# Layer-0 modulation columns moved from matmuls to Vector dot products during the q/k and v projections, with a new pool layout and earlier attention prefetch

A Trainium2 kernel in Tile, reviewed for correctness before it was run.

## The reference

~~~python
import math
import jax, jax.numpy as jnp
from jax import lax
import numpy as np
D_MODEL = 1024
BATCH = 1
SEQ = 128
DEPTH = 2
DEC_BATCH = 1
DEC_SEQ = 1024
PAST_LEN = 128
GRID_W = 64
N_MIXERS = 2
N_ATTN_LAYERS = (DEPTH + 1) // 2
N_HYENA_LAYERS = DEPTH // 2
N_HEADS = 8
HEAD_DIM = D_MODEL // N_HEADS // 2
V_DIM = 2 * HEAD_DIM
ROPE_PAIRS = HEAD_DIM // 4
ROPE_BASE = 10000.0
Q_BLOCK = 128
FILT_BANDS = 16
FILT_EMB = 1 + 2 * FILT_BANDS
FILT_ORDER = 64
FILT_TARGET = 1e-2
FILT_FAST_PCT = 0.3
FILT_SLOW_PCT = 1.5
FILT_EPS = 1e-6
D_FF = -(-8 * D_MODEL // (3 * 256)) * 256
EPS = 1e-6
SUBLN_EPS = 1e-5
kernel_name = "diffattn_hyena_hybrid_dit_step"
def rmsnorm(x, g, eps=EPS):
    xf = x.astype(jnp.float32)
    y = xf * lax.rsqrt(jnp.mean(xf * xf, axis=-1, keepdims=True) + eps)
    return (y * g.astype(jnp.float32)).astype(x.dtype)
def adaln(cvec, w, b):
    m = jax.nn.silu(cvec) @ w + b
    return jnp.split(m, 6, axis=-1)
def modulate(h, shift, scale):
    return h * (1.0 + scale) + shift
def swiglu(h, w_gu, w_down):
    g, u = jnp.split(h @ w_gu, 2, axis=-1)
    return (jax.nn.silu(g) * u) @ w_down
def axial_rope(L):
    rows = L // GRID_W
    r, col = jnp.meshgrid(jnp.arange(rows, dtype=jnp.float32), jnp.arange(GRID_W, dtype=jnp.float32), indexing="ij")
    inv = ROPE_BASE ** (-jnp.arange(ROPE_PAIRS, dtype=jnp.float32) / ROPE_PAIRS)
    ang = jnp.stack([r.reshape(-1)[:, None] * inv, col.reshape(-1)[:, None] * inv], axis=1)
    return jnp.cos(ang), jnp.sin(ang)
def apply_rope(x, cos, sin):
    xs = x.reshape(x.shape[:-1] + (2, 2, ROPE_PAIRS))
    x1, x2 = xs[..., 0, :], xs[..., 1, :]
    c = cos[:, None, None].astype(x.dtype)
    s = sin[:, None, None].astype(x.dtype)
    out = jnp.stack([x1 * c - x2 * s, x2 * c + x1 * s], axis=-2)
    return out.reshape(x.shape)
def diff_qkv(h, w_qkv):
    B, L, _ = h.shape
    q, k, v = jnp.split(h @ w_qkv, 3, axis=-1)
    return (q.reshape(B, L, N_HEADS, 2, HEAD_DIM),
            k.reshape(B, L, N_HEADS, 2, HEAD_DIM),
            v.reshape(B, L, N_HEADS, V_DIM))
def diff_lambda(lam_params, layer_idx):
    lp = lam_params.astype(jnp.float32)
    lam_init = 0.8 - 0.6 * math.exp(-0.3 * layer_idx)
    lam = jnp.exp(jnp.sum(lp[0] * lp[1])) - jnp.exp(jnp.sum(lp[2] * lp[3])) + lam_init
    return lam, lam_init
def diff_attend(q, k, v, lam):
    B, Lq = q.shape[:2]
    nblk = Lq // Q_BLOCK
    scale = HEAD_DIM ** -0.5
    qb = q.reshape(B, nblk, Q_BLOCK, N_HEADS, 2, HEAD_DIM).transpose(1, 0, 2, 3, 4, 5)
    def block(qi):
        s = jnp.einsum("bqhpd,bkhpd->bhpqk", qi, k, preferred_element_type=jnp.float32) * scale
        p = jax.nn.softmax(s, axis=-1)
        a = p[:, :, 0] - lam * p[:, :, 1]
        return jnp.einsum("bhqk,bkhe->bqhe", a.astype(v.dtype), v)
    o = lax.map(block, qb)
    return o.transpose(1, 0, 2, 3, 4).reshape(B, Lq, N_HEADS, V_DIM)
def diff_out(o, subln_g, lam_init, w_o):
    o = rmsnorm(o, subln_g, SUBLN_EPS) * (1.0 - lam_init)
    B, L = o.shape[:2]
    return o.reshape(B, L, N_HEADS * V_DIM) @ w_o
def implicit_filter(L, w1, b1, w2, b2, w3, b3, freq):
    f32 = jnp.float32
    pos = jnp.arange(L, dtype=f32)
    t = pos / max(L - 1, 1)
    w = 2.0 * math.pi * pos / L
    bands = jnp.linspace(1e-4, FILT_BANDS - 1, FILT_BANDS, dtype=f32)
    z = jnp.concatenate([t[:, None], jnp.cos(w[:, None] * bands), -jnp.sin(w[:, None] * bands)], axis=-1)
    fr = freq.astype(f32)
    hdn = jnp.sin(fr * (z @ w1.astype(f32) + b1.astype(f32)))
    hdn = jnp.sin(fr * (hdn @ w2.astype(f32) + b2.astype(f32)))
    h = (hdn @ w3.astype(f32) + b3.astype(f32)).reshape(L, 2, D_MODEL)
    deltas = jnp.abs(jnp.linspace(math.log(FILT_TARGET) / FILT_SLOW_PCT,
                                  math.log(FILT_TARGET) / FILT_FAST_PCT, D_MODEL, dtype=f32))
    h = h * jnp.exp(-t[:, None, None] * deltas)
    return h / (jnp.sum(jnp.abs(h), axis=(0, 1), keepdims=True) + FILT_EPS)
def bidir_fftconv(v, filt):
    B, L, D = v.shape
    n = 2 * L
    h_f, h_b = filt[:, 0], filt[:, 1]
    kk = jnp.concatenate([h_f, jnp.zeros((1, D), filt.dtype), h_b[:0:-1]], axis=0)
    vf = jnp.fft.rfft(v.astype(jnp.float32), n=n, axis=1)
    kf = jnp.fft.rfft(kk, n=n, axis=0)
    return jnp.fft.irfft(vf * kf[None], n=n, axis=1)[:, :L]
def hyena(h, w_in, b_in, conv_w, conv_b, fw1, fb1, fw2, fb2, fw3, fb3, freq, skip, w_out, b_out):
    B, L, D = h.shape
    u = h @ w_in + b_in
    up = jnp.pad(u, ((0, 0), (1, 1), (0, 0)))
    u = up[:, :-2] * conv_w[0] + up[:, 1:-1] * conv_w[1] + up[:, 2:] * conv_w[2] + conv_b
    x0, x1, v = jnp.split(u, 3, axis=-1)
    filt = implicit_filter(L, fw1, fb1, fw2, fb2, fw3, fb3, freq)
    v = v * x1
    y = bidir_fftconv(v, filt).astype(h.dtype) + v * skip
    return (y * x0) @ w_out + b_out
def setup_inputs(seed: int = 0) -> dict:
    key = jax.random.key(seed)
    ks = jax.random.split(key, 40)
    f32 = jnp.float32
    def nrm(i, shape, scale=1.0):
        return jax.random.normal(ks[i], shape, f32) * scale
    D = D_MODEL
    NA, NH = N_ATTN_LAYERS, N_HYENA_LAYERS
    return {
        "x_prompt": nrm(0, (BATCH, SEQ, D)),
        "x_sample": nrm(1, (DEC_BATCH, DEC_SEQ, D)),
        "cache_k": nrm(2, (DEC_BATCH, NA, PAST_LEN, N_HEADS, 2, HEAD_DIM)),
        "cache_v": nrm(3, (DEC_BATCH, NA, PAST_LEN, N_HEADS, V_DIM)),
        "c": nrm(4, (DEC_BATCH, D)),
        "c_ctx": nrm(5, (D,)),
        "ada_w": nrm(6, (DEPTH, D, 6 * D), 0.5 * D ** -0.5),
        "ada_b": nrm(7, (DEPTH, 6 * D), 0.01),
        "norm1_g": 1.0 + nrm(8, (DEPTH, D), 0.01),
        "norm2_g": 1.0 + nrm(9, (DEPTH, D), 0.01),
        "attn_w_qkv": nrm(10, (NA, D, 3 * D), D ** -0.5),
        "attn_lambda": nrm(11, (NA, 4, HEAD_DIM), 0.1),
        "attn_subln_g": 1.0 + nrm(12, (NA, V_DIM), 0.01),
        "attn_w_o": nrm(13, (NA, D, D), D ** -0.5),
        "hy_w_in": nrm(14, (NH, D, 3 * D), D ** -0.5),
        "hy_b_in": nrm(15, (NH, 3 * D), 0.01),
        "hy_conv_w": nrm(16, (NH, 3, 3 * D), 3 ** -0.5),
        "hy_conv_b": nrm(17, (NH, 3 * D), 0.01),
        "filt_w1": nrm(18, (NH, FILT_EMB, FILT_ORDER), FILT_EMB ** -0.5),
        "filt_b1": nrm(19, (NH, FILT_ORDER), 0.1),
        "filt_w2": nrm(20, (NH, FILT_ORDER, FILT_ORDER), FILT_ORDER ** -0.5),
        "filt_b2": nrm(21, (NH, FILT_ORDER), 0.1),
        "filt_w3": nrm(22, (NH, FILT_ORDER, 2 * D), FILT_ORDER ** -0.5),
        "filt_b3": nrm(23, (NH, 2 * D), 0.1),
        "filt_freq": 1.0 + nrm(24, (NH, FILT_ORDER), 0.01),
        "hy_skip": nrm(25, (NH, D)),
        "hy_w_out": nrm(26, (NH, D, D), D ** -0.5),
        "hy_b_out": nrm(27, (NH, D), 0.01),
        "ffn_w_gu": nrm(28, (DEPTH, D, 2 * D_FF), D ** -0.5),
        "ffn_w_down": nrm(29, (DEPTH, D_FF, D), D_FF ** -0.5),
        "final_g": 1.0 + nrm(30, (D,), 0.01),
    }
def reference(x_prompt, x_sample, cache_k, cache_v, c, c_ctx, ada_w, ada_b, norm1_g, norm2_g,
              attn_w_qkv, attn_lambda, attn_subln_g, attn_w_o,
              hy_w_in, hy_b_in, hy_conv_w, hy_conv_b, filt_w1, filt_b1, filt_w2, filt_b2,
              filt_w3, filt_b3, filt_freq, hy_skip, hy_w_out, hy_b_out,
              ffn_w_gu, ffn_w_down, final_g):
    def hy_params(j):
        return (hy_w_in[j], hy_b_in[j], hy_conv_w[j], hy_conv_b[j], filt_w1[j], filt_b1[j],
                filt_w2[j], filt_b2[j], filt_w3[j], filt_b3[j], filt_freq[j], hy_skip[j],
                hy_w_out[j], hy_b_out[j])
    xp = x_prompt
    ctx_k, ctx_v = [], []
    for i in range(DEPTH):
        j = i // N_MIXERS
        sh1, sc1, g1, sh2, sc2, g2 = adaln(c_ctx, ada_w[i], ada_b[i])
        h = modulate(rmsnorm(xp, norm1_g[i]), sh1, sc1)
        if i % N_MIXERS == 0:
            lam, lam_init = diff_lambda(attn_lambda[j], i)
            q, k, v = diff_qkv(h, attn_w_qkv[j])
            out = diff_out(diff_attend(q, k, v, lam), attn_subln_g[j], lam_init, attn_w_o[j])
            ctx_k.append(k)
            ctx_v.append(v)
        else:
            out = hyena(h, *hy_params(j))
        xp = xp + g1 * out
        h = modulate(rmsnorm(xp, norm2_g[i]), sh2, sc2)
        xp = xp + g2 * swiglu(h, ffn_w_gu[i], ffn_w_down[i])
    y_prompt = rmsnorm(xp, final_g)
    new_cache_k = jnp.stack(ctx_k, axis=1)
    new_cache_v = jnp.stack(ctx_v, axis=1)
    xs = x_sample
    cos, sin = axial_rope(xs.shape[1])
    cmod = c[:, None, :]
    for i in range(DEPTH):
        j = i // N_MIXERS
        sh1, sc1, g1, sh2, sc2, g2 = adaln(cmod, ada_w[i], ada_b[i])
        h = modulate(rmsnorm(xs, norm1_g[i]), sh1, sc1)
        if i % N_MIXERS == 0:
            lam, lam_init = diff_lambda(attn_lambda[j], i)
            q, k, v = diff_qkv(h, attn_w_qkv[j])
            q = apply_rope(q, cos, sin)
            k = apply_rope(k, cos, sin)
            k_all = jnp.concatenate([cache_k[:, j].astype(k.dtype), k], axis=1)
            v_all = jnp.concatenate([cache_v[:, j].astype(v.dtype), v], axis=1)
            out = diff_out(diff_attend(q, k_all, v_all, lam), attn_subln_g[j], lam_init, attn_w_o[j])
        else:
            out = hyena(h, *hy_params(j))
        xs = xs + g1 * out
        h = modulate(rmsnorm(xs, norm2_g[i]), sh2, sc2)
        xs = xs + g2 * swiglu(h, ffn_w_gu[i], ffn_w_down[i])
    y_sample = rmsnorm(xs, final_g)
    return (y_prompt, y_sample, new_cache_k, new_cache_v)
_drawn_inputs = setup_inputs
def setup_inputs(seed=0):
    import zlib
    import numpy as np
    out = dict(_drawn_inputs(seed))
    spreads = {}
    factors = {'norm1_g': 6.027,
     'norm2_g': 8.0,
     'attn_subln_g': 21.845,
     'hy_b_in': 8.0,
     'hy_conv_b': 8.0,
     'filt_b1': 5.793,
     'filt_b2': 6.425,
     'filt_b3': 3.693,
     'filt_freq': 8.0,
     'hy_b_out': 64.0,
     'final_g': 28.635}
    for name, (base, spread) in spreads.items():
        noise = np.random.default_rng([zlib.crc32(name.encode()), seed]).standard_normal(out[name].shape)
        drawn = base * np.exp(spread * noise) if base else spread * noise
        out[name] = __import__('jax').numpy.asarray(drawn.astype(out[name].dtype))
    for name, factor in factors.items():
        out[name] = (out[name] * factor).astype(out[name].dtype)
    return out
~~~

## The kernel before

This version passed the check below.

Parts that the change does not touch are left out, as marked.

~~~python
import math
from contextlib import ExitStack
import numpy as np
import concourse.bass as bass
import concourse.tile as tile
from concourse import mybir
F32 = mybir.dt.float32
F32R = mybir.dt.float32r
AF = mybir.ActivationFunctionType
ALU = mybir.AluOpType
AX = mybir.AxisListType
ENG = mybir.EngineType
P = 128
D = 1024
KT = D // P
LS = 1024
LP = 128
NT = LS + LP
NCH = 3
CH = NT // NCH
NH = 8
DFF = 2816
HT = DFF // P
NKEY = LP + LS
EPS = 1e-6
SUBLN_EPS = 1e-5
LAM_INIT = 0.8 - 0.6 * math.exp(-0.3 * 0)
FILT_EPS = 1e-6
SWAP16 = [(i + 16) % 32 for i in range(32)]
MAGIC = 12582912.0
TWO_PI_HI = 6.28125
TWO_PI_MID = float(np.float32(2.0 * math.pi - TWO_PI_HI))
TWO_PI_LO = float(2.0 * math.pi - TWO_PI_HI - float(np.float32(2.0 * math.pi - TWO_PI_HI)))
PI_DOWN = 3.1415925
PACE = 7
LOW = "vpvpvpvp"
LO = "ppppppppvpvpvpvpvpvpvpvp"
def pieces(c):
    return [(0, CH, 0)] if c < 2 else [(0, 256, 0), (256, CH, 1)]
def shape_constants():
# ... lines 41 to 63 left out
    dec = dec.reshape(2, P, 4, KT, P).transpose(3, 1, 2, 0, 4)
    decp = np.exp((-tp_[:, None] * deltas).astype(f)).astype(f).reshape(LP, KT, P).transpose(1, 0, 2)
    out["k_decay"] = np.concatenate([dec.reshape(KT, P, 8 * P), decp], axis=2)
    k = np.arange(256)
    tm = np.arange(LS)
    ph = 2 * math.pi * ((2 * k[None, :] + 1) * tm[:, None] % 4096) / 4096
    fm = np.concatenate([np.cos(ph), -np.sin(ph)], axis=1)
    out["k_fwd"] = fm.reshape(2, P, 4, 512).transpose(1, 2, 0, 3).reshape(P, 8 * 512)
    gm = fm.T / 1024.0
    out["k_inv"] = gm.reshape(4, P, 256, 4).transpose(1, 3, 0, 2).reshape(P, 16 * 256)
    k = np.arange(128)
    tm = np.arange(LP)
    ph = 2 * math.pi * ((2 * k[None, :] + 1) * tm[:, None] % 512) / 512
    out["k_small"] = np.concatenate([np.cos(ph), -np.sin(ph), np.cos(ph).T / 128.0, -np.sin(ph).T / 128.0], axis=1)
    out["k_ident"] = np.eye(P)
    return {n: np.ascontiguousarray(v.astype(f)) for n, v in out.items()}
STEPS = [
    [(1, "load"), (0, "t2"), (-1, "skip"), (0, "m0")],
    [(0, "t3"), (0, "m1")],
    [(0, "more"), (1, "t0"), (0, "m2")],
    [(1, "t1"), (0, "m3"), (-1, "out")],
]
FIN = "pvpvvpvv"
EARLY = 4
AHEAD = (2, 3, 4, 5)
ORDER = (2, 0, 1)
ROWS_FROM = 5
HALF = NT // 2
SUB = HALF // 2
GROUPS = [4, 4, 4, 4, 2, 4]
def column_tiles(w):
    k, n = w.shape
    return w.reshape(k // P, P, n // P, P).transpose(2, 1, 0, 3).reshape(n // P, P, k)
def layout(i):
    i = {n: np.asarray(v) for n, v in i.items()}
    out = {}
    x = np.concatenate([i["x_sample"][0], i["x_prompt"][0]], axis=0)
    out["xt"] = x.T.reshape(KT, P, NT)
    ck = i["cache_k"].reshape(LP, NH, P)
    out["ckt"] = ck.transpose(1, 2, 0)
    out["cv"] = i["cache_v"].reshape(LP, NH, P).transpose(1, 0, 2)
    cols = [
        i["ada_b"], i["norm1_g"], i["norm2_g"], i["hy_b_in"], i["hy_conv_w"], i["hy_conv_b"], i["hy_skip"], i["hy_b_out"],
        i["final_g"], i["attn_subln_g"],
    ]
    out["cols"] = np.concatenate([c.reshape(-1, P) for c in cols], axis=0).T
    out["cvec"] = np.stack([i["c"].reshape(KT, P), i["c_ctx"].reshape(KT, P)], axis=1).transpose(2, 0, 1)
    out["crow"] = np.concatenate([i["c"].reshape(-1), i["c_ctx"].reshape(-1)])
    out["ada_t"] = i["ada_w"][1][:, 512 * ROWS_FROM :].T.reshape(-1, P, D)
    out["lam"] = i["attn_lambda"].reshape(-1)
    out["ada_w"] = i["ada_w"].reshape(2, 4, 2, P, 12, 512).transpose(0, 4, 1, 3, 2, 5).reshape(2, 12, 4, P, 1024)
    out["w_qk"] = column_tiles(i["attn_w_qkv"][0][:, : 2 * D])
    out["w_v"] = i["attn_w_qkv"][0][:, 2 * D :].reshape(2, 4, P, 4, 256).transpose(3, 0, 2, 1, 4).reshape(8, P, 1024)
    out["w_o"] = column_tiles(i["attn_w_o"][0])
    out["w_in"] = column_tiles(i["hy_w_in"][0])
    out["w_out"] = column_tiles(i["hy_w_out"][0])
    out["w_gu"] = np.stack([column_tiles(w) for w in i["ffn_w_gu"]])
    wd, parts, at = i["ffn_w_down"].reshape(2, HT, P, D), [], 0
    for m in GROUPS:
        n = 1024 // m
        parts.append(wd[:, at : at + m].reshape(2, m, P, D // n, n).transpose(0, 3, 2, 1, 4).reshape(2, D // n, P, 1024))
        at += m
    out["w_down"] = np.concatenate(parts, axis=1)
    out["fw1"] = i["filt_w1"][0]
    out["fw2"] = i["filt_w2"][0]
    w3 = np.concatenate([i["filt_w3"][0], i["filt_b3"]], axis=0)
    out["fw3"] = w3.reshape(65, 2, KT, P).transpose(2, 0, 1, 3)
    out["fvec"] = np.concatenate([i["filt_b1"], i["filt_b2"], i["filt_freq"]], axis=0).T
    return {n: np.ascontiguousarray(v) for n, v in out.items()}
class Net:
    def __init__(self, nc, tc, ins, outs):
        self.nc, self.tc, self.i, self.o = nc, tc, ins, outs
        self.n = 0
    def tl(self, pool, shape, dt=F32, tag=None, bufs=None):
        self.n += 1
        return pool.tile(shape, dt, tag=tag, bufs=bufs, name=f"{tag}_{self.n}")
    def pool(self, name, **kw):
        return self.tc.tile_pool(name=name, bufs=1, reuse_waits="tile", **kw)
    def run(self):
        with (
            self.pool("const") as self.cp,
            self.tc.tile_pool(name="dram", bufs=1, space=bass.MemoryType.DRAM) as self.dp,
            self.pool("w") as self.wp,
        ):
            self.scratch()
            self.plan_weights()
            self.open_h(("hh", "hl"))
            with ExitStack() as stack:
                self.phases(stack)
            self.hstack.close()
    def open_h(self, tags=("hs", "hs")):
        self.hstack = ExitStack()
        self.hp = self.hstack.enter_context(self.pool("h"))
        self.htags = tags
    def htile(self, shape, dt=F32, which=0):
        return self.tl(self.hp, shape, dt, tag=self.htags[which], bufs=6 if self.htags[0] == self.htags[1] else 3)
    def hpair(self):
        return tuple(self.htile([P, KT, CH], F32R, w) for w in range(2))
    def open_mm(self):
        self.mstack = ExitStack()
        self.pp = self.mstack.enter_context(self.pool("ps2", space=bass.MemoryType.PSUM))
    def phases(self, stack):
        psum = bass.MemoryType.PSUM
        taps = ExitStack()
        with ExitStack() as side:
            self.nt = 2
            start = ExitStack()
            self.pp = start.enter_context(self.pool("ps0", space=psum))
            with self.pool("n0", side="right") as self.np_:
                self.ntp = self.np_
                self.constants()
                with self.pool("filt") as self.sp:
                    self.filters()
                with self.pool("qkv") as self.sp:
                    self.lam()
                    self.qk()
            self.np_ = side.enter_context(self.pool("n1", side="right"))
            with self.pool("atb") as self.sp:
                scores, sums = ExitStack(), ExitStack()
                self.ap = scores.enter_context(self.pool("ata"))
                self.v()
                start.close()
                self.pt = stack.enter_context(self.pool("pst", space=psum))
                self.pp = sums.enter_context(self.pool("ps1", space=psum))
                def scored():
                    sums.close()
                    self.open_mm()
                def weighed():
                    scores.close()
                    self.xp = side.enter_context(self.pool("x0", side="right"))
                    self.load_x(self.i["xt"])
                self.attention(scored, weighed)
            step = self.ffn(0, lambda: self.follow(1, 0))
            step()
            self.h = self.next
            self.up = taps.enter_context(self.pool("uv"))
            first = self.taps(16, 8)
            while len(self.ready) < 3:
                self.fetch()
            self.save_x(self.d_x)
            self.bstack.close()
        with taps, self.pool("tab") as self.tp:
            with self.pool("hyin") as self.sp:
                self.hyena_in(first)
            with self.pool("conv") as self.sp:
# ... lines 209 to 268 left out
    def lin(self, out, w, xh, xl, ks=range(KT)):
        for k in ks:
            self.three(out, w[0][:, k], w[1][:, k], xh[:, k], xl[:, k], k == 0, k == KT - 1)
    def constants(self):
        nc, i, cp = self.nc, self.i, self.cp
        cv = self.tl(cp, [P, KT, 2], tag="cvec")
# ... lines 275 to 300 left out
        self.den = self.tl(cp, [P, KT, 2], tag="den")
    def lam(self):
        nc, i = self.nc, self.i
        lp = self.tl(self.sp, [P, 256], tag="lp")
# ... lines 305 to 312 left out
        nc.vector.tensor_tensor(out=self.neglam, in0=ex[:, 1:2], in1=ex[:, 0:1], op=ALU.subtract)
    def ada_step(self, l, cc, raws=None, load=True):
        nc = self.nc
        ps = self.aux()
        for u in range(4):
            raw = raws[u] if raws else self.tl(self.sp, [P, 2, 512], tag="araw", bufs=2)
            if load:
                nc.sync.dma_start(raw, self.i["ada_w"][l, cc, u].rearrange("p (k c) -> p k c", k=2))
            for k in range(2):
                for g in range(4):
# ... lines 323 to 329 left out
                    )
        sb = self.tl(self.np_, [P, P], tag="ndg", bufs=2)
        nc.scalar.activation(sb, ps[:, 0:P], AF.Copy)
        pt = self.aux()
        nc.tensor.transpose(pt[:, 0:P], sb, self.ident)
        nc.vector.tensor_tensor(
            out=self.ada[l][:, 4 * cc : 4 * cc + 4],
            in0=pt[:, 0:P].rearrange("p (g r) -> p g r", g=4)[:, :, 0:2],
            in1=self.ada_b[l][:, 4 * cc : 4 * cc + 4].unsqueeze(2).to_broadcast([P, 4, 2]),
            op=ALU.add,
        )
    def row_vectors(self):
        nc = self.nc
        self.rows = self.tl(self.sp, [P, 2, D], tag="rows")
        nc.sync.dma_start(self.rows.rearrange("p g k -> p (g k)"), self.i["crow"].partition_broadcast(P))
        nc.scalar.activation(self.rows, self.rows, AF.Silu)
        self.junk = self.tl(self.sp, [P, D], tag="junk")
    def row_step(self, t):
        nc, at = self.nc, t + 4 * ROWS_FROM
        raw = self.tl(self.sp, [P, 2, 512], tag="araw", bufs=2).rearrange("p k c -> p (k c)")
        nc.sync.dma_start(raw, self.i["ada_t"][t])
        for g in range(2):
            nc.vector.scalar_tensor_tensor(
                out=self.junk,
                in0=raw,
                scalar=1.0,
                in1=self.rows[:, g],
                op0=ALU.mult,
                op1=ALU.mult,
                accum_out=self.ada[1][:, at, g : g + 1],
            )
        if t % 4 == 3:
            o = self.ada[1][:, at - 3 : at + 1]
            b = self.ada_b[1][:, at - 3 : at + 1].unsqueeze(2).to_broadcast([P, 4, 2])
            nc.vector.tensor_tensor(out=o, in0=o, in1=b, op=ALU.add)
    def scales(self, l, which):
        nc = self.nc
        o = 24 * which
        g = (self.n1, self.n2)[which][l]
        a = self.tl(self.cp, [P, KT, 2], tag=f"A{l}{which}")
        nc.vector.scalar_tensor_tensor(
            out=a,
            in0=self.ada[l][:, o + 8 : o + 16],
            scalar=1.0,
            in1=g.unsqueeze(2).to_broadcast([P, KT, 2]),
            op0=ALU.add,
            op1=ALU.mult,
        )
        return a, self.ada[l][:, o : o + 8]
    def gate(self, l, which):
        o = 24 * which
        return self.ada[l][:, o + 16 : o + 24]
    def square(self, c, k, x=None):
        nc = self.nc
        xs = self.whole(c, k) if x is None else [(x, 0, CH, 0)]
        if k == 0:
            self.acc[c] = self.tl(self.np_, [P, CH], tag="nacc", bufs=3)
            for y, s, e, _ in xs:
                nc.scalar.activation(self.acc[c][:, s:e], y, AF.Square)
# ... lines 389 to 397 left out
    fin = False
    def rstd(self, c, early=False):
        parts = self.rstd_parts(c, early)
        next(parts)
        return next(parts)
    def rstd_parts(self, c, early=False):
        nc, acc = self.nc, self.acc[c] if isinstance(self.acc[c], tuple) else [self.acc[c]]
        ps = self.aux()
# ... lines 406 to 453 left out
    def start(self):
# ... lines 455 to 474 left out
        def source(c, k):
            if c < len(xs):
                return xs[c][:, k]
            t = self.tl(self.np_, [P, CH], tag="nt", bufs=self.nt)
            nc.sync.dma_start(t, i["xt"][k][:, CH * c : CH * c + CH])
            return t
        for c in range(NCH):
            for k in range(KT):
                self.square(c, k, source(c, k))
                yield
            rs = self.rstd(c, True)
            hh, hl = self.hpair()
            self.h.append((hh, hl))
            for k in range(KT):
                t = source(c, k)
                nc.vector.tensor_tensor(out=t, in0=rs, in1=t, op=ALU.mult)
                for s, e, g in pieces(c):
                    nc.scalar.activation(t[:, s:e], t[:, s:e], AF.Identity, scale=a[:, k, g : g + 1], bias=sh[:, k, g : g + 1])
                nc.scalar.activation(hh[:, k], t, AF.Copy)
                (nc.vector if LO[8 * c + k] == "v" else nc.gpsimd).tensor_tensor(
                    out=hl[:, k], in0=t, in1=hh[:, k].bitcast(F32), op=ALU.subtract
                )
                yield
    def early_ada(self):
        order, raws = [(cc, u) for cc in range(4, 4 + EARLY) for u in range(4)], {}
        for n, (cc, u) in enumerate(order):
            if n % 3 == 0:
                slot = self.htile([P, 3, 2, 512], F32, 1)
            raws[cc, u] = slot[:, n % 3]
            self.nc.sync.dma_start(raws[cc, u], self.i["ada_w"][0, cc, u].rearrange("p (k c) -> p k c", k=2))
            if u == 3:
                self.ada_step(0, cc, [raws[cc, v] for v in range(4)], False)
                yield
    def qk(self):
        nc, i, h = self.nc, self.i, self.h
        rope = self.tl(self.sp, [P, 2, LS], tag="rope")
        nc.scalar.dma_start(rope, i["k_rope"])
        for t in range(16):
            w = self.weights()
            isk, hd = t // 8, t % 8
            for c in range(NCH):
                ps = self.mm()
                self.lin(ps[:, :CH], w, *h[c])
                n = CH if c < 2 else 256
                if c == 2:
                    pr = self.tl(self.sp, [P, P], tag="pqk", bufs=2)
                    nc.scalar.activation(pr, ps[:, 256:CH], AF.Copy)
                    nc.sync.dma_start(self.d_p[hd][isk], pr)
                    if isk:
                        nc.sync.dma_start(self.o["kt"][hd], pr)
                raw = self.tl(self.sp, [P, CH], tag="qraw", bufs=3)
                nc.scalar.activation(raw[:, :n], ps[:, :n], AF.Copy, scale=0.125 if isk == 0 else 1.0)
# ... lines 527 to 529 left out
                nc.vector.tensor_tensor(out=raw[:, :n], in0=raw[:, :n], in1=rope[:, 0, s], op=ALU.mult)
                nc.gpsimd.tensor_tensor(out=rot[:, :n], in0=rot[:, :n], in1=rope[:, 1, s], op=ALU.mult)
                nc.vector.tensor_tensor(out=raw[:, :n], in0=raw[:, :n], in1=rot[:, :n], op=ALU.add)
                hi = self.tl(self.sp, [P, CH], F32R, tag="qhi", bufs=3)
                lo = self.tl(self.sp, [P, CH], F32R, tag="qlo", bufs=3)
                self.split(hi[:, :n], lo[:, :n], raw[:, :n])
                for j, y in enumerate((hi, lo)):
                    d, off = (self.d_k, P + CH * c) if isk else (self.d_q, CH * c)
                    nc.sync.dma_start(d[hd][j][:, off : off + n], y[:, :n].bitcast(F32))
            if t % 2:
                if t // 2 < 8 - EARLY:
                    self.ada_step(0, 4 + EARLY + t // 2)
                u = t // 2
                raw = self.tl(self.sp, [P, P], tag="ckr", bufs=2)
                nc.scalar.dma_start(raw, i["ckt"][u])
                hl = self.tl(self.sp, [P, 2, P], F32R, tag="ckh", bufs=2)
                self.split(hl[:, 0], hl[:, 1], raw)
                for l in range(2):
                    nc.scalar.dma_start(self.d_k[u][l][:, 0:P], hl[:, l].bitcast(F32))
    def v(self):
        nc, h = self.nc, self.h
        self.tc.keep_in_program_order(nc.scalar.preload_act_table_set("natural_log_exp_and_others"))
        self.zp = self.tl(self.cp, [P, 2, KT], tag="zp")
        self.sp_ = self.tl(self.cp, [P, KT], tag="ssp")
        for j in range(4):
            ws = [[y.rearrange("p (a b) c -> p a (b c)", b=2) for y in w] for w in self.weights(2)]
            for n, tok in enumerate((8, 0, 1, 2, 3, 4, 5, 6, 7)):
                hh, hl = h[tok // 3]
                ts_ = slice(P * (tok % 3), P * (tok % 3) + P)
                ps = self.mm()[:, :256]
                for k in range(KT):
                    a, b = (y[:, k % 4] for y in ws[k // 4])
                    self.three(ps, hh[:, k, ts_], hl[:, k, ts_], a, b, k == 0, k == KT - 1)
                if tok < 8:
                    v = self.tl(self.sp, [P, 256], tag="at", bufs=2)
                    nc.scalar.activation(v, ps, AF.Copy)
                    nc.scalar.dma_start(self.d_v[j][P * tok : P * tok + P, :], v)
                else:
                    vp = self.tl(self.sp, [P, 256], tag="v", bufs=2)
                    nc.scalar.activation(vp, ps, AF.Copy)
                    nc.scalar.dma_start(self.o["v"][:, 256 * j : 256 * j + 256], vp)
                if n in (2, 5):
                    u = n // 3
                    self.prompt_head(2 * j + u, vp[:, P * u : P * u + P])
    def prompt_head(self, hd, v):
        nc, ap = self.nc, self.ap
        pp = self.tl(ap, [P, 2, P], tag="pr0", bufs=3)
        nc.sync.dma_start(pp, self.d_p[hd].rearrange("a p t -> p a t"))
        e = self.tl(ap, [P, 2, P], tag="pr1", bufs=2)
        zz = self.zp[:, :, hd]
        for p in range(2):
            sc = self.aux()
            r = slice(64 * p, 64 * p + 64)
            nc.tensor.matmul(sc[:, 0:P], pp[r, 0], pp[r, 1], start=True, stop=True)
            nm = self.tl(ap, [P, 1], tag="nm", bufs=4)
            nc.vector.tensor_reduce(out=nm, in_=sc[:, 0:P], axis=AX.X, op=ALU.max, negate=True)
            nc.vector.tensor_scalar(out=nm, in0=nm, scalar1=0.125, scalar2=None, op0=ALU.mult)
            nc.scalar.activation(e[:, p], sc[:, 0:P], AF.Exp, scale=0.125, bias=nm, accum_out=zz[:, p : p + 1])
        self.blend(e[:, 0], e[:, 1], zz)()
        a = e[:, 0]
        tr = self.aux()
        nc.tensor.transpose(tr[:, 0:P], a, self.ident)
        at = self.tl(ap, [P, P], tag="pr0", bufs=3)
        nc.scalar.activation(at, tr[:, 0:P], AF.Copy)
        po = self.aux()
        nc.tensor.matmul(po[:, 0:P], at, v, start=True, stop=True)
        o = self.tl(ap, [P, P], tag="pr1", bufs=2)
        nc.vector.tensor_copy(o, po[:, 0:P])
        nc.scalar.activation(at, po[:, 0:P], AF.Square, accum_out=self.sp_[:, hd : hd + 1])
        nc.scalar.dma_start(self.d_o[:, hd], o)
    def blend(self, a, b, zz, parts=()):
        nc = self.nc
# ... lines 602 to 612 left out
    def pin(self, start, engines=(ENG.PE, ENG.DVE, ENG.Activation)):
        cur = self.nc.cur_bb.bb.instructions
        last = {}
        for ins in cur[start:]:
            if isinstance(ins, mybir.BassTilePoolBoundary):
                continue
            if ins.engine in engines:
                if ins.engine in last:
                    self.tc.add_manual_dep(
                        ins,
                        last[ins.engine].name,
                        mybir.DependencyInfo(mybir.DependencyClass.NoSync, mybir.DependencyReason.DATA),
                        reason="order",
                    )
                last[ins.engine] = ins
    def attention(self, scored, weighed):
        nc, i, sp = self.nc, self.i, self.sp
        self.h = [None] * NCH
        for c in ORDER:
            self.h[c] = self.hpair()
        start = len(nc.cur_bb.bb.instructions)
        st, late, todo, done, units = {}, [], [], None, [(hd, qt) for hd in range(NH) for qt in range(8)]
        n = len(units)
        for j in range(n + 2):
            u = units[j] if j < n else None
            w = units[j - 1] if 0 < j <= n else None
            v = units[j - 2] if j > 1 else None
            if u:
                self.queries(*u, st)
                sc = [self.scores(*u, st, 0)]
            if v:
                at = self.tl(sp, [P, 9, P], tag="at", bufs=2)
                a = st.pop(("a", v))
                tr = [self.turn(a, at, 0, 4), self.turn(a, at, 4, 4)]
                for t in tr:
                    self.keep(*t)
            if u:
                self.weigh(*u, st, 0, sc[0])
# ... lines 651 to 656 left out
            if u:
                sc.append(self.scores(*u, st, 1))
            if v:
                self.keep(*self.turn(a, at, 8, 1))
# ... lines 661 to 684 left out
                nc.sync.dma_start(ob, self.d_o)
                late = self.head_out(NH, ob, self.zp, self.sp_)
        self.collect(*done, st)
        late = self.head_out(done[0], *st.pop(done[0])[2:])
        for f in [f for g in late for f in g]:
            f()
        self.pin(start)
    def head_in(self, hd, st):
        nc, i, sp = self.nc, self.i, self.sp
        kk = self.tl(self.ap, [P, 2, 2, NKEY], F32R, tag="kk", bufs=2)
        for u in range(2):
            dst = kk[64 * u : 64 * u + 64].rearrange("r l p t -> r (l p) t")
            nc.sync.dma_start(dst.bitcast(F32), self.d_k[hd].rearrange("l (p r) t -> r (l p) t", p=2))
        v = self.tl(sp, [P, 9, P], tag="v", bufs=2)
        nc.sync.dma_start(v[:, 0], i["cv"][hd])
        nc.sync.dma_start(v[:, 1:9], self.d_v[hd // 2][:, P * (hd % 2) : P * (hd % 2) + P].rearrange("(a p) e -> p a e", p=P))
        ob = self.tl(self.wp, [P, KT, P], tag="raw", bufs=2)
        zz = self.tl(sp, [P, 2, KT], tag="zz", bufs=3)
        ss = self.tl(sp, [P, KT], tag="ss", bufs=3)
        st[hd] = (kk, v, ob, zz, ss)
    def queries(self, hd, qt, st):
        nc, sp = self.nc, self.sp
        if qt == 0:
            self.head_in(hd, st)
        if qt % 2 == 0:
            q = self.tl(self.ap, [P, 2, 256], F32R, tag="qs", bufs=2)
            for l in range(2):
                src = self.d_q[hd][l].rearrange("(p r) t -> r p t", p=2)
                nc.sync.dma_start(q[64 * l : 64 * l + 64].bitcast(F32), src[:, :, P * qt : P * qt + 256])
            st["q"] = q
    def scores(self, hd, qt, st, p):
        nc, kk = self.nc, st[hd][0]
        sc = self.tl(self.pp, [P, 3, 512], tag="sc", bufs=2)
        lhs = st["q"][:, p, P * (qt % 2) : P * (qt % 2) + P]
        for c in range(3):
            ks = slice(CH * c, CH * c + CH)
            nc.tensor.matmul(sc[:, c, :CH], lhs, kk[:, 0, p, ks], start=True, stop=False)
            nc.tensor.matmul(sc[:, c, :CH], lhs, kk[:, 1, p, ks], start=False, stop=True)
        return sc[:, :, :CH]
    def weigh(self, hd, qt, st, p, sv):
        nc, sp = self.nc, self.sp
        nm = self.tl(self.ap, [P, 1], tag="nm", bufs=4)
        nc.vector.tensor_reduce(out=nm, in_=sv, axis=AX.XY, op=ALU.max, negate=True)
        e = self.tl(self.ap, [P, NKEY], tag=f"pr{p}", bufs=3 - p)
        nc.scalar.activation(
            e.rearrange("p (a b) -> p a b", a=3), sv, AF.Exp, bias=nm, accum_out=st[hd][3][:, p, qt : qt + 1]
        )
        st.setdefault(("e", (hd, qt)), []).append(e)
    def turn(self, a, at, b0, m):
        tr = self.bank()
# ... lines 735 to 737 left out
    def keep(self, dst, src):
        self.nc.scalar.activation(dst, src, AF.Copy)
    def values(self, hd, at, st):
        v, po = st[hd][1], self.bank()
        for b in range(9):
            self.nc.tensor.matmul(po[:, :P], at[:, b], v[:, b], start=b == 0, stop=b == 8)
        return po
    def collect(self, hd, qt, st):
        nc, ob, ss = self.nc, st[hd][2], st[hd][4]
        sq = self.tl(self.sp, [P, P], tag="sq", bufs=1)
        nc.scalar.activation(sq, ob[:, qt], AF.Square, accum_out=ss[:, qt : qt + 1])
    def head_out(self, hd, ob, zz, ss):
        nc, sp = self.nc, self.sp
        z2 = self.tl(sp, [P, KT], tag="z2", bufs=2)
# ... lines 752 to 793 left out
    def x(self, c, k):
# ... lines 795 to 800 left out
        return [(w[:, at + s : at + e], s, e, g) for s, e, g in pieces(2)]
    def residual(self, ps, d, c, gate, last=False):
        for x, s, e, g in self.x(c, d):
            self.nc.vector.scalar_tensor_tensor(
# ... lines 805 to 871 left out
    def side_sums(self, g, u, out=None):
        nc, tt = self.nc, self.tt
        ADD, SUB = ALU.add, ALU.subtract
# ... lines 875 to 897 left out
    def gate_up(self, l, low, bx, bt, tp, apply):
        nc, tt, pool = self.nc, self.tt, self.nc.gpsimd
        ADD, LESS, MUL = ALU.add, ALU.subtract, ALU.mult
        ops = {1: low[0], 2: low[1]}
        st = {t: {"w": {}} for t in range(HT + 1)}
        def raws(t):
            if t < HT:
                st[t]["raw"] = self.side_load(l, t)
# ... lines 906 to 994 left out
        def silu(n, ps):
            nc.scalar.activation(spot[n], ps, AF.Silu)
        def close(t, n, ps):
            tt(spot[n], ps, spot[n], MUL)
            store(t, n % 2, spot[n])
        def chain(dst, src, pre=None, lag=1, at={}):
            n = len(src)
            for j in range(n + 2 * lag):
# ... lines 1003 to 1010 left out
                if j in at:
                    at[j]()
        def rows(*ops):
            return [(t[0][:, k], t[1][:, k]) for t in ops for k in range(4)]
        chain(rows(*high), bb + ee, lambda k: apply(NCH - 1, k, rs), 1, {5: lambda: silu(0, gate), 8: lambda: close(0, 0, up)})
# ... lines 1016 to 1100 left out
    def down(self, l, after, bx, first):
# ... lines 1102 to 1115 left out
        for n, m in enumerate(GROUPS):
            last = n == len(GROUPS) - 1
            act = acts.pop(0)
            if not last:
                acts.append(load(at, GROUPS[n + 1]))
                at += GROUPS[n + 1]
            if last:
                step = after()
            per = D * m // 1024
            for us in ([0], [1, 2, 3]) if last else [[u] for u in range(per)]:
# ... lines 1126 to 1129 left out
                        for e in range(8 // per):
                            d = 8 // per * u + e
                            ps = self.mm()
                            for k in range(m):
                                self.three(ps[:, :CH], w[0][:, k, e], w[1][:, k, e], *act(c, k), k == 0, k == m - 1)
                            self.residual(ps, d, c, gate, last)
                            if last and d == 2 and c != ORDER[0]:
                                step()
                if l == 0 and n:
                    if ada < ROWS_FROM:
                        self.ada_step(1, ada)
                        ada += 1
                    for _ in range(2):
                        if rows < 4 * (12 - ROWS_FROM):
                            self.row_step(rows)
                            rows += 1
            if n == 0:
                early.close()
                bx.close()
                self.bstack = ExitStack()
                self.ntp = self.sp = self.bstack.enter_context(self.pool(f"ffn{l}", side="right"))
                if l == 0:
                    self.row_vectors()
        return step
    def tt(self, o, a, b, op, eng=None):
        (eng or self.nc.vector).tensor_tensor(out=o, in0=a, in1=b, op=op)
    def table(self, pool, src, n, tag, raw_pool, raw_tag, step, bufs=1):
        hi = self.tl(pool, [P, n], F32R, tag=tag + "h")
        lo = self.tl(pool, [P, n], F32R, tag=tag + "l")
        for o in range(0, n, step):
            raw = self.tl(raw_pool, [P, step], tag=raw_tag, bufs=bufs)
            self.nc.sync.dma_start(raw, src[:, o : o + step])
            self.split(hi[:, o : o + step], lo[:, o : o + step], raw)
        return hi, lo
    def forward_table(self, pool, raw_pool, raw_tag):
        t = self.table(pool, self.i["k_fwd"], 4096, "t", raw_pool, raw_tag, 2048, 2 if raw_tag == "filt" else 1)
        self.fwd = [t.rearrange("p (j m f) -> p j m f", j=4, m=2) for t in t]
    def sine(self, halves, vec, j):
# ... lines 1168 to 1172 left out
        b, fr = vec[:r, j : j + 1], vec[:r, 2:3]
        for k, ps in enumerate(halves):
            nc.vector.tensor_scalar(out=x[:, w * k : w * k + w], in0=ps, scalar1=b, scalar2=fr, op0=ALU.add, op1=ALU.mult)
        nc.vector.tensor_scalar(out=q, in0=x, scalar1=1.0 / (2.0 * math.pi), scalar2=MAGIC, op0=ALU.mult, op1=ALU.add)
# ... lines 1177 to 1181 left out
    def filters(self):
        nc, i, sp = self.nc, self.i, self.sp
        H, N = NT // 2, NT // 4
# ... lines 1185 to 1208 left out
        for c in cols:
            halves = []
            for r in (0, 64):
# ... lines 1212 to 1214 left out
                )
                halves.append(ps[0:64, :N])
            xs.append(self.sine(halves, vec, 1))
        for c, x in zip(cols, xs):
            for k in range(2):
                mark = nc.scalar.activation(hid[0:64, H * k + c.start : H * k + c.stop], x[:, N * k : N * k + N], AF.Sin)
        hids = [self.tl(sp, [65, NT], F32R, tag="hid" + n) for n in "hl"]
        for q in range(2):
            c = slice(H * q, H * q + H)
            nc.scalar.activation(hids[0][:, c], hid[:, c], AF.Copy)
            nc.vector.tensor_tensor(out=hids[1][:, c], in0=hid[:, c], in1=hids[0][:, c].bitcast(F32), op=ALU.subtract)
        self.forward_table(sp, sp, "filt")
        self.d_w = [self.tl(self.dp, [P, 2, P], F32, f"d_w{c}") for c in range(KT)]
        with self.tc.issue_after(mark.ins):
            w = [self.filter_weights(0), self.filter_weights(1)]
        cur = self.filter_time(0, hids, w.pop(0))
        rest, ada = self.start(), self.early_ada()
        next(rest)
        for _ in cur:
            pass
        for ct in range(KT):
            with self.tc.issue_after(mark.ins):
                for _ in range(PACE):
                    next(rest, None)
            z = self.zs
            if ct + 2 < KT:
                w.append(self.filter_weights(ct + 2))
            nxt = self.filter_time(ct + 1, hids, w.pop(0)) if ct + 1 < KT else iter(())
            next(nxt, None)
            for _ in range(AHEAD.count(ct)):
                next(ada, None)
            self.filter_spectrum(ct, 0, *z[0])
            next(nxt, None)
            self.filter_spectrum(ct, 1, *z[1])
            next(nxt, None)
        for _ in rest:
            pass
    def dft(self, out, zh, zl, cols, j):
        for m in range(2):
            a, f = 2 * j + m, [t[:, j, m, cols] for t in self.fwd]
            self.three(out, zh[:, a], zl[:, a], *f, first=m == 0, last=m == 1)
    def filter_weights(self, ct):
        nc, i, sp, tt = self.nc, self.i, self.sp, self.tt
        dec = self.tl(self.wp, [P, 8, P], tag="raw", bufs=2)
        nc.sync.dma_start(dec, i["k_decay"][ct][:, 0:LS].rearrange("p (a c) -> p a c", a=8))
        decp = self.tl(self.np_, [P, P], tag="ndg", bufs=2)
        nc.sync.dma_start(decp, i["k_decay"][ct][:, LS : LS + P])
        w3 = self.tl(sp, [65, 2, P], tag="w3", bufs=2)
# ... lines 1263 to 1271 left out
    def filter_time(self, ct, hid, w):
        nc, i, sp, tt = self.nc, self.i, self.sp, self.tt
        ADD, SUB, MUL = ALU.add, ALU.subtract, ALU.mult
# ... lines 1275 to 1318 left out
    def filter_spectrum(self, ct, part, zh, zl):
        nc, i, sp, tt = self.nc, self.i, self.sp, self.tt
        ADD, SUB = ALU.add, ALU.subtract
        main = slice(256 * part, 256 * part + 256)
        f = self.tl(sp, [P, 4, 256], tag="bf", bufs=3)
        K = self.tl(sp, [P, 4, 256], tag="bf", bufs=3)
        X = self.mm()
# ... lines 1326 to 1385 left out
    def untap(self, u, ps, c, d):
        for s, e, g in pieces(c):
            o = CH * c + 1 + 2 * g
            self.nc.scalar.activation(u[:, o + s : o + e], ps[:, s:e], AF.Identity, bias=self.b_in[:, d : d + 1])
    def store(self, dst, y, queue):
        queue.dma_start(dst[:, 0:LS], y[:, 0:LS])
        queue.dma_start(dst[:, LS:NT], y[:, LS + 2 : LS + 2 + LP])
    def spectrum(self, ct, z):
        nc, sp, tt = self.nc, self.sp, self.tt
        ADD, SUB, MUL = ALU.add, ALU.subtract, ALU.mult
        K = self.tl(sp, [P, 2, 4, 256], tag="K", bufs=1)
        nc.sync.dma_start(K, self.d_f[ct])
        K = K.rearrange("p r q f -> p q r f")
# ... lines 1399 to 1418 left out
        V = self.tl(sp, [P, 4, 2, 256], tag="cb", bufs=1)
# ... lines 1420 to 1424 left out
        Y = self.tl(sp, [P, 4, 2, 256], tag="ca", bufs=1)
        T = self.tl(sp, [P, 4, 2, 256], tag="cc", bufs=1)
# ... lines 1427 to 1435 left out
        Z = self.tl(sp, [P, 4, 2, 256], tag="cc", bufs=1)
# ... lines 1437 to 1478 left out
    def short_conv(self, c0, z, f):
        nc, sp, tt = self.nc, self.sp, self.tt
        ADD, SUB, MUL = ALU.add, ALU.subtract, ALU.mult
# ... lines 1482 to 1489 left out
        K = self.tl(sp, [P, 2, 512], tag="gt", bufs=2)
        Y = self.tl(sp, [P, 2, 512], tag="zt", bufs=1)
        T = self.tl(sp, [P, 2, 512], tag="yo", bufs=1)
# ... lines 1493 to 1521 left out
    def conv_tile(self, ct):
        nc, sp, tt = self.nc, self.sp, self.tt
        SUB, MUL = ALU.subtract, ALU.mult
# ... lines 1525 to 1592 left out
_OUTS = {"y": (NCH, P, KT, CH), "kt": (NH, P, LP), "v": (LP, D)}
def build(arrays):
    import concourse.bacc as bacc
    nc = bacc.Bacc("TRN2", target_bir_lowering=False, num_devices=1)
    ins = {
        n: nc.dram_tensor(n, a.shape, mybir.dt.from_np(a.dtype), kind="ExternalInput").ap() for n, a in arrays.items()
    }
    outs = {n: nc.dram_tensor(f"out_{n}", s, F32, kind="ExternalOutput").ap() for n, s in _OUTS.items()}
# ... lines 1601 to 1614 left out
~~~

## The change

The change takes adaLN column tiles 16 to 47 of layer 0 off the TensorEngine. Each is computed as two Vector dot products of a transposed weight tile with the broadcast silu(c) rows, 16 during the q/k projection and 16 during the v projection. The silu rows live in a new right-side pool, and the prompt-head tiles get a small temporary pool. The attention key and query tiles get a pool of their own, so that the first head's loads can start during the v projection, placed behind chosen prompt-head loads with `issue_after`.

~~~diff
--- before.py
+++ after.py
@@ -1,6 +1,6 @@
 import math
-from contextlib import ExitStack
+from contextlib import ExitStack, nullcontext
 import numpy as np
 import concourse.bass as bass
 import concourse.tile as tile
 from concourse import mybir
@@ -83,12 +83,10 @@
     [(0, "more"), (1, "t0"), (0, "m2")],
     [(1, "t1"), (0, "m3"), (-1, "out")],
 ]
 FIN = "pvpvvpvv"
-EARLY = 4
-AHEAD = (2, 3, 4, 5)
 ORDER = (2, 0, 1)
-ROWS_FROM = 5
+ROWS_FROM = (4, 5)
 HALF = NT // 2
 SUB = HALF // 2
 GROUPS = [4, 4, 4, 4, 2, 4]
 def column_tiles(w):
@@ -108,9 +106,10 @@
     ]
     out["cols"] = np.concatenate([c.reshape(-1, P) for c in cols], axis=0).T
     out["cvec"] = np.stack([i["c"].reshape(KT, P), i["c_ctx"].reshape(KT, P)], axis=1).transpose(2, 0, 1)
     out["crow"] = np.concatenate([i["c"].reshape(-1), i["c_ctx"].reshape(-1)])
-    out["ada_t"] = i["ada_w"][1][:, 512 * ROWS_FROM :].T.reshape(-1, P, D)
+    for l, n in enumerate(ROWS_FROM):
+        out[f"ada_t{l}"] = i["ada_w"][l][:, 512 * n :].T.reshape(-1, P, D)
     out["lam"] = i["attn_lambda"].reshape(-1)
     out["ada_w"] = i["ada_w"].reshape(2, 4, 2, P, 12, 512).transpose(0, 4, 1, 3, 2, 5).reshape(2, 12, 4, P, 1024)
     out["w_qk"] = column_tiles(i["attn_w_qkv"][0][:, : 2 * D])
     out["w_v"] = i["attn_w_qkv"][0][:, 2 * D :].reshape(2, 4, P, 4, 256).transpose(3, 0, 2, 1, 4).reshape(8, P, 1024)
@@ -168,22 +167,26 @@
         with ExitStack() as side:
             self.nt = 2
             start = ExitStack()
             self.pp = start.enter_context(self.pool("ps0", space=psum))
-            with self.pool("n0", side="right") as self.np_:
-                self.ntp = self.np_
-                self.constants()
-                with self.pool("filt") as self.sp:
-                    self.filters()
-                with self.pool("qkv") as self.sp:
-                    self.lam()
-                    self.qk()
-            self.np_ = side.enter_context(self.pool("n1", side="right"))
+            self.np_ = start.enter_context(self.pool("n0", side="right"))
+            self.ntp = self.np_
+            self.constants()
+            with self.pool("filt") as self.sp:
+                self.filters()
+            rows = start.enter_context(self.pool("rows", side="right"))
+            with self.pool("qkv") as self.sp:
+                self.lam()
+                self.row_vectors(rows)
+                self.qk()
             with self.pool("atb") as self.sp:
                 scores, sums = ExitStack(), ExitStack()
+                self.kp = scores.enter_context(self.pool("atk"))
+                with self.pool("atp") as self.ap:
+                    self.v()
+                start.close()
+                self.np_ = side.enter_context(self.pool("n1", side="right"))
                 self.ap = scores.enter_context(self.pool("ata"))
-                self.v()
-                start.close()
                 self.pt = stack.enter_context(self.pool("pst", space=psum))
                 self.pp = sums.enter_context(self.pool("ps1", space=psum))
                 def scored():
                     sums.close()
@@ -337,32 +340,34 @@
             in0=pt[:, 0:P].rearrange("p (g r) -> p g r", g=4)[:, :, 0:2],
             in1=self.ada_b[l][:, 4 * cc : 4 * cc + 4].unsqueeze(2).to_broadcast([P, 4, 2]),
             op=ALU.add,
         )
-    def row_vectors(self):
+    def row_vectors(self, pool):
         nc = self.nc
-        self.rows = self.tl(self.sp, [P, 2, D], tag="rows")
-        nc.sync.dma_start(self.rows.rearrange("p g k -> p (g k)"), self.i["crow"].partition_broadcast(P))
+        self.rows = self.tl(pool, [P, 2, D], tag="rows")
+        nc.scalar.dma_start(self.rows.rearrange("p g k -> p (g k)"), self.i["crow"].partition_broadcast(P))
         nc.scalar.activation(self.rows, self.rows, AF.Silu)
-        self.junk = self.tl(self.sp, [P, D], tag="junk")
-    def row_step(self, t):
-        nc, at = self.nc, t + 4 * ROWS_FROM
-        raw = self.tl(self.sp, [P, 2, 512], tag="araw", bufs=2).rearrange("p k c -> p (k c)")
-        nc.sync.dma_start(raw, self.i["ada_t"][t])
-        for g in range(2):
-            nc.vector.scalar_tensor_tensor(
-                out=self.junk,
-                in0=raw,
-                scalar=1.0,
-                in1=self.rows[:, g],
-                op0=ALU.mult,
-                op1=ALU.mult,
-                accum_out=self.ada[1][:, at, g : g + 1],
-            )
-        if t % 4 == 3:
-            o = self.ada[1][:, at - 3 : at + 1]
-            b = self.ada_b[1][:, at - 3 : at + 1].unsqueeze(2).to_broadcast([P, 4, 2])
-            nc.vector.tensor_tensor(out=o, in0=o, in1=b, op=ALU.add)
+        self.junk = self.tl(pool, [P, D], tag="junk")
+    def row_step(self, l, t, queue, pool=None):
+        nc, at, ada = self.nc, t + 4 * ROWS_FROM[l], self.ada[l]
+        raw = self.tl(pool or self.sp, [P, 2, 512], tag="araw", bufs=2).rearrange("p k c -> p (k c)")
+        queue.dma_start(raw, self.i[f"ada_t{l}"][t])
+        def dots():
+            for g in range(2):
+                nc.vector.scalar_tensor_tensor(
+                    out=self.junk,
+                    in0=raw,
+                    scalar=1.0,
+                    in1=self.rows[:, g],
+                    op0=ALU.mult,
+                    op1=ALU.mult,
+                    accum_out=ada[:, at, g : g + 1],
+                )
+            if t % 4 == 3:
+                o = ada[:, at - 3 : at + 1]
+                b = self.ada_b[l][:, at - 3 : at + 1].unsqueeze(2).to_broadcast([P, 4, 2])
+                nc.vector.tensor_tensor(out=o, in0=o, in1=b, op=ALU.add)
+        return dots
     def scales(self, l, which):
         nc = self.nc
         o = 24 * which
         g = (self.n1, self.n2)[which][l]
@@ -494,24 +499,15 @@
                 (nc.vector if LO[8 * c + k] == "v" else nc.gpsimd).tensor_tensor(
                     out=hl[:, k], in0=t, in1=hh[:, k].bitcast(F32), op=ALU.subtract
                 )
                 yield
-    def early_ada(self):
-        order, raws = [(cc, u) for cc in range(4, 4 + EARLY) for u in range(4)], {}
-        for n, (cc, u) in enumerate(order):
-            if n % 3 == 0:
-                slot = self.htile([P, 3, 2, 512], F32, 1)
-            raws[cc, u] = slot[:, n % 3]
-            self.nc.sync.dma_start(raws[cc, u], self.i["ada_w"][0, cc, u].rearrange("p (k c) -> p k c", k=2))
-            if u == 3:
-                self.ada_step(0, cc, [raws[cc, v] for v in range(4)], False)
-                yield
     def qk(self):
         nc, i, h = self.nc, self.i, self.h
         rope = self.tl(self.sp, [P, 2, LS], tag="rope")
         nc.scalar.dma_start(rope, i["k_rope"])
         for t in range(16):
             w = self.weights()
+            dots = self.row_step(0, t, nc.sync)
             isk, hd = t // 8, t % 8
             for c in range(NCH):
                 ps = self.mm()
                 self.lin(ps[:, :CH], w, *h[c])
@@ -536,19 +532,18 @@
                 for j, y in enumerate((hi, lo)):
                     d, off = (self.d_k, P + CH * c) if isk else (self.d_q, CH * c)
                     nc.sync.dma_start(d[hd][j][:, off : off + n], y[:, :n].bitcast(F32))
             if t % 2:
-                if t // 2 < 8 - EARLY:
-                    self.ada_step(0, 4 + EARLY + t // 2)
                 u = t // 2
                 raw = self.tl(self.sp, [P, P], tag="ckr", bufs=2)
                 nc.scalar.dma_start(raw, i["ckt"][u])
                 hl = self.tl(self.sp, [P, 2, P], F32R, tag="ckh", bufs=2)
                 self.split(hl[:, 0], hl[:, 1], raw)
                 for l in range(2):
                     nc.scalar.dma_start(self.d_k[u][l][:, 0:P], hl[:, l].bitcast(F32))
+            dots()
     def v(self):
-        nc, h = self.nc, self.h
+        nc, h, self.marks = self.nc, self.h, []
         self.tc.keep_in_program_order(nc.scalar.preload_act_table_set("natural_log_exp_and_others"))
         self.zp = self.tl(self.cp, [P, 2, KT], tag="zp")
         self.sp_ = self.tl(self.cp, [P, KT], tag="ssp")
         for j in range(4):
@@ -567,15 +562,18 @@
                 else:
                     vp = self.tl(self.sp, [P, 256], tag="v", bufs=2)
                     nc.scalar.activation(vp, ps, AF.Copy)
                     nc.scalar.dma_start(self.o["v"][:, 256 * j : 256 * j + 256], vp)
+                if n % 2 == 1:
+                    self.row_step(0, 16 + 4 * j + n // 2, nc.gpsimd, self.ap)()
                 if n in (2, 5):
                     u = n // 3
                     self.prompt_head(2 * j + u, vp[:, P * u : P * u + P])
     def prompt_head(self, hd, v):
         nc, ap = self.nc, self.ap
         pp = self.tl(ap, [P, 2, P], tag="pr0", bufs=3)
-        nc.sync.dma_start(pp, self.d_p[hd].rearrange("a p t -> p a t"))
+        mark = nc.sync.dma_start(pp, self.d_p[hd].rearrange("a p t -> p a t"))
+        self.marks.append(mark.ins)
         e = self.tl(ap, [P, 2, P], tag="pr1", bufs=2)
         zz = self.zp[:, :, hd]
         for p in range(2):
             sc = self.aux()
@@ -637,9 +635,10 @@
             u = units[j] if j < n else None
             w = units[j - 1] if 0 < j <= n else None
             v = units[j - 2] if j > 1 else None
             if u:
-                self.queries(*u, st)
+                with self.tc.issue_after(self.marks[6 if j else 4]) if j in (0, 2, 8) else nullcontext():
+                    self.queries(*u, st)
                 sc = [self.scores(*u, st, 0)]
             if v:
                 at = self.tl(sp, [P, 9, P], tag="at", bufs=2)
                 a = st.pop(("a", v))
@@ -690,9 +689,9 @@
             f()
         self.pin(start)
     def head_in(self, hd, st):
         nc, i, sp = self.nc, self.i, self.sp
-        kk = self.tl(self.ap, [P, 2, 2, NKEY], F32R, tag="kk", bufs=2)
+        kk = self.tl(self.kp, [P, 2, 2, NKEY], F32R, tag="kk", bufs=2)
         for u in range(2):
             dst = kk[64 * u : 64 * u + 64].rearrange("r l p t -> r (l p) t")
             nc.sync.dma_start(dst.bitcast(F32), self.d_k[hd].rearrange("l (p r) t -> r (l p) t", p=2))
         v = self.tl(sp, [P, 9, P], tag="v", bufs=2)
@@ -706,9 +705,9 @@
         nc, sp = self.nc, self.sp
         if qt == 0:
             self.head_in(hd, st)
         if qt % 2 == 0:
-            q = self.tl(self.ap, [P, 2, 256], F32R, tag="qs", bufs=2)
+            q = self.tl(self.kp, [P, 2, 256], F32R, tag="qs", bufs=2)
             for l in range(2):
                 src = self.d_q[hd][l].rearrange("(p r) t -> r p t", p=2)
                 nc.sync.dma_start(q[64 * l : 64 * l + 64].bitcast(F32), src[:, :, P * qt : P * qt + 256])
             st["q"] = q
@@ -1135,22 +1134,22 @@
                             self.residual(ps, d, c, gate, last)
                             if last and d == 2 and c != ORDER[0]:
                                 step()
                 if l == 0 and n:
-                    if ada < ROWS_FROM:
+                    if ada < ROWS_FROM[1]:
                         self.ada_step(1, ada)
                         ada += 1
                     for _ in range(2):
-                        if rows < 4 * (12 - ROWS_FROM):
-                            self.row_step(rows)
+                        if rows < 4 * (12 - ROWS_FROM[1]):
+                            self.row_step(l + 1, rows, nc.sync)()
                             rows += 1
             if n == 0:
                 early.close()
                 bx.close()
                 self.bstack = ExitStack()
                 self.ntp = self.sp = self.bstack.enter_context(self.pool(f"ffn{l}", side="right"))
                 if l == 0:
-                    self.row_vectors()
+                    self.row_vectors(self.sp)
         return step
     def tt(self, o, a, b, op, eng=None):
         (eng or self.nc.vector).tensor_tensor(out=o, in0=a, in1=b, op=op)
     def table(self, pool, src, n, tag, raw_pool, raw_tag, step, bufs=1):
@@ -1227,9 +1226,9 @@
         self.d_w = [self.tl(self.dp, [P, 2, P], F32, f"d_w{c}") for c in range(KT)]
         with self.tc.issue_after(mark.ins):
             w = [self.filter_weights(0), self.filter_weights(1)]
         cur = self.filter_time(0, hids, w.pop(0))
-        rest, ada = self.start(), self.early_ada()
+        rest = self.start()
         next(rest)
         for _ in cur:
             pass
         for ct in range(KT):
@@ -1240,10 +1239,8 @@
             if ct + 2 < KT:
                 w.append(self.filter_weights(ct + 2))
             nxt = self.filter_time(ct + 1, hids, w.pop(0)) if ct + 1 < KT else iter(())
             next(nxt, None)
-            for _ in range(AHEAD.count(ct)):
-                next(ada, None)
             self.filter_spectrum(ct, 0, *z[0])
             next(nxt, None)
             self.filter_spectrum(ct, 1, *z[1])
             next(nxt, None)
~~~

## The check

The check is the build for the chip, then a run in the instruction-level simulator with its race detector on. The run must end, and the outputs must be finite and agree with the reference within bounds. The ways it can end:

A. it passes
B. a data race: two accesses to the same memory (SBUF, PSUM or DRAM) that nothing orders, a PSUM bank conflict among them
C. a semaphore race: a wait that different increments can meet, or an increment or clear that is not ordered with a wait and can change what the wait sees
D. deadlock or hang: instructions wait on each other for ever, whether the build finds the cycle, the simulator stops, or the run times out
E. NaN or inf turns up in an output or on the way
F. wrong values: finite, but they differ from the reference by more than the check allows
G. a read of memory that was never written or still holds another tile's data, or an access out of bounds
H. the build refuses the kernel: no space, an operand or instruction that the hardware rules do not allow, or a check of the builder such as low-precision accumulation
I. the chip stops the program with an error

## The review, before the run

**Coverage of `ada[0]`.** `ROWS_FROM[0] = 4` gives `ada_t0` (6144 − 2048)/128 = 32 tiles. `qk` issues t = 0..15. `v` issues `16 + 4 * j + n // 2` for n = 1, 3, 5, 7 and j = 0..3, which is 16..31. With `at = t + 16` this fills columns 16..47, the same set as the old `ada_step` calls for cc = 4..11. The bias add fires at t % 4 == 3, after all four of its columns; in `v` that is n = 7. Nothing shown reads these columns before `v` ends, since the first layer input needs only columns 0..15. Column order g = 0 for `c` and g = 1 for `c_ctx` matches `cvec`.

**Layer 1.** `ada_t1` starts at 512·5, and the loop bound `4 * (12 - ROWS_FROM[1])` is 28 tiles. `row_step` returns a closure, and every caller runs it: `dots()` ends each `qk` trip, and the other two sites call it at once.

**Buffers of `row_step`.** `araw` has two slots in `qkv`, and in `atp` during `v`. Each tile is written by one DMA and read by two Vector instructions before its release. `junk` is written by Vector alone. `rows` is loaded by DMA and then silu'd in place by ScalarE. Tile tracks each of these dependencies. Moving the `v` loads to `nc.gpsimd` is legal: they are plain fp32 copies into SBUF.

**Pool lifetimes.** The right side opens `n0`, then `rows`; `start.close()` pops `rows`, `n0`, then `ps0`, and only then is `n1` opened. The left side is `atb`, `atk`, `atp` (closed), `ata`; `scores.close()` pops `ata`, then `atk`. Each side is last in, first out. `rows` stays open through all of `v`, and `self.ap` is rebound to `ata` before attention. `ntp` still names a closed pool until `down` rebinds it, exactly as before.

**Removal of `early_ada`.** It took extra `hl` slots. Fewer tiles of that tag cannot create a new slot wait.

**Prefetch edges.** `marks` gets one SP DMA per prompt head, eight in all, so indices 4 and 6 exist. The NoSync edges run from later-traced SP loads to earlier ones, so they add no cycle. At j = 0, 2 and 8 the loads use two `kk` slots, and `qs` slots come free in code order. The head's `v` load shares tag `v` with the four `vp` tiles. Head 0 reuses the slot of the j = 2 `vp`, freed after prompt head 5. Because a slot is granted only after that release is scheduled, the load cannot sit ahead of `marks[5]` on SP. `pin` does not constrain SP.

**Numerics.** These are fp32 dots of length 1024 in the form already used and passing for layer 1.

**Least trusted place: SBUF space during `v`.**
- `kk` takes 2 × 18432 B and `qs` 2 × 2048 B, so `atk` is 40960 B.
- `atp` holds 3072 + 2048 + 8192 B plus `nm`, about 13.4 KB.
- `rows` is 8192 + 4096 = 12288 B.
- Together they are about 66.7 KB plus `n0`. The old attention peak had about 64.1 KB in `ata` plus `n1`.

The increase is about 2.6 KB plus the difference between `n0` and `n1`; `n0` carries at least 3 KB of `nt` tiles.

The Trainium skill's page "SBUF — State Buffer" gives about 208 KiB usable per partition. Six `h` tiles take 73.7 KB, and the `w` pool perhaps 33 to 41 KB. The margin therefore cannot be closed from the visible lines.

Delaying `ata` until `n0` and `rows` are closed keeps its 23 KB of `pr0`/`pr1` out of this peak. The attention phase itself is no larger than before, because `atk` plus `ata` equals the old `ata`. In `qk` the extra 12 KB falls in a phase much smaller than `filt`.

Chances: A 77%, B 3%, C 1%, D 5%, E 1%, F 2%, G 2%, H 8%, I 1%.

Forecast: A

## The result

The version passed the check. It also gave the right result on a Trainium2 chip.

## Which parts matter

Each of these was run through the same check:

- the change without its part at lines 571 to 641 (from `if n in (2, 5):`) of the kernel before: read memory that it had not written, or went out of bounds ("RuntimeError: Attempt to read data for sbuf tensor ada0_136_214 (id: 12) accessed memory that's uninitialized")

## Why

**Every column of `ada[0]` has a writer.** With `ROWS_FROM = (4, 5)`, `at = t + 16` for layer 0. `qk` runs t = 0..15 and writes columns 16..31. `v` runs `self.row_step(0, 16 + 4 * j + n // 2, nc.gpsimd, self.ap)()` at n = 1, 3, 5, 7 for j = 0..3, so t = 16..31 and columns 32..47.

The reduced run bears this out. It left out lines 571 to 641, which hold three things: the row steps in `v`, the `marks.append` and the `issue_after` in `attention`. The simulator then refused a read of `ada0_136_214` as uninitialized.

The missing writers are the 16 row steps. `scales(0, 1)` reads columns 32..39 and hands on 24..31 as the shift, and `gate(0, 1)` hands on 40..47, so columns 32..47 are needed. The edges write no data. A bound of 12 instead of 16 tiles, or a `dots` that is returned but never called, would leave the same kind of hole.

**Dots, bias and slots.** Each dot writes one column through `accum_out=ada[:, at, g : g + 1]`. The bias add at `t % 4 == 3` reads four columns written earlier by Vector, and Tile places the wait. In `qk` the DMA goes out at the top of the trip and `dots()` runs at its end. At most one `araw` tile of a trip is therefore open against two slots. The two dots of a tile, with the silu rows of `c` and of `c_ctx`, share `junk`, which only Vector writes.

**Pools.** `start` holds `ps0`, `n0` and `rows`, and it closes after `v`. The last row step therefore still has `rows` and `junk`. `n1` opens only after `n0` and `rows` have gone. `ata` also opens after that, so its large `pr0` and `pr1` tiles never stand beside `rows`. Had `rows` closed at the end of `qk`, as `n0` did before, the steps in `v` would have read a closed pool's tiles (not run).

**Prefetch.** `kk` and `qs` live in `atk`, which opens before `v()`, and not in `ata`, which now opens after it, so head 0 can load while `v` runs. The delicate tile is the head's `v`, which shares its tag and two slots with `vp`:
- Head 0 takes the slot of the `vp` of j = 2, which prompt heads 4 and 5 use.
- Head 1 takes the slot of the `vp` of j = 3, which prompt heads 6 and 7 use.

In code order the `vp` tile and its prompt heads come first and the attention head's `v` load comes later. For the `v` loads the edges reach only `marks[4]` for head 0 and `marks[6]` for head 1. They alone do not keep the `v` load behind the second prompt head's `pp` load on SP. The build, which finds slot deadlocks, accepted the order.

**Space.** The visible lines left a few KB unproven. The build accepted the kernel, so it fits; by how much is not shown.

**Not settled.** No run isolates the edges. The reduced run reached the simulator without them, but it also lacked the row steps in `v`, so it shows only that the build of that reduced form does not need them. Whether they are needed for the result, or only place the loads in time, is not run. No timing is shown.

## On a chip

The version also gave the right result on a Trainium2 chip, so for that run the values are settled beyond the simulator. Time is left open: the `ada_t0` loads in `v` go through `nc.gpsimd`, and the Trainium skill's page "SBUF — State Buffer" says descriptor generation on that path stalls while the Vector engine runs in a two-port mode. No measurement is shown.

## The review in hindsight

The forecast was right. The deciding step was the count under "Coverage of `ada[0]`": `qk` gives t = 0..15, `v` gives 16..31, and `at = t + 16` fills columns 16..47. The reduced run confirms that the half in `v` matters, because without it a read of `ada0` is uninitialized. The check that every caller runs the returned closure belongs to the same proof.

Two places were thinner. The review worked out the shared `v` slot only for head 0. The same case returns at j = 8, where head 1's `v` load takes the slot of the last `vp`, used through prompt head 7, while the edge reaches only `self.marks[6]`. It was not counted.

For head 0 the argument was "a slot is granted only after that release is scheduled". That was asserted from the scheduler's general behaviour; no line of the kernel shows it. The outcome agrees with it.

On space the review said that the margin could not be closed from the visible lines and kept 8% for H. That was fair, since the sizes of `n0`, `n1` and the `w` pool depend on lines left out.

## What to carry to other kernels

When the writes of one tile are moved from one helper to another and split over several loops, list the index range that each loop writes and check that the union, with the writes that stayed where they were, covers what the readers take. Here the part left out took away one loop's writes, and the simulator stopped at a read of uninitialized SBUF. When a helper now returns a closure, check that every call site runs it.
